# A change to a kernel

A Trainium2 kernel in raw Bass. Each change is traced through the code before it is run; then its result is given, and at the end why.

## The inputs

From the reference program:

~~~python
D_MODEL = 1024
BATCH = 1
SEQ = 512
DEPTH = 1
N_META = 16
SB_BLOCK = 128
PAD = SB_BLOCK - N_META
SB_HEADS = 8
SB_HEAD_DIM = 64
SB_WIDTH = SB_HEADS * SB_HEAD_DIM
DN_HEADS = 8
DN_HEAD_DIM = 64
DN_WIDTH = DN_HEADS * DN_HEAD_DIM
DN_CONV = 4
DN_CHUNK = 64
PEER_HEADS = 8
PEER_N_KEYS = 128
PEER_N_EXPERTS = PEER_N_KEYS * PEER_N_KEYS
PEER_QUERY_DIM = 256
PEER_HALF = PEER_QUERY_DIM // 2
PEER_TOPK = 16
PEER_TOKEN_BLOCK = 256
EPS = 1e-6
IN_SPLITS = [SB_WIDTH, SB_WIDTH, SB_WIDTH, 3 * DN_WIDTH, DN_WIDTH, DN_HEADS, DN_HEADS, D_MODEL, D_MODEL]
IN_COLS = sum(IN_SPLITS)
kernel_name = "hybrid_stickbreak_gdn_peer_block"
_drawn_inputs = setup_inputs
def setup_inputs(seed: int = 0) -> dict:
    key = jax.random.key(seed)
    ks = jax.random.split(key, 20)
    f32 = jnp.float32
    def nrm(k, shape, s):
        return jax.random.normal(k, shape, f32) * s
    dt = jnp.exp(jax.random.uniform(ks[8], (DEPTH, DN_HEADS), f32, np.log(1e-3), np.log(1e-1)))
    return {
        "x": nrm(ks[0], (BATCH, SEQ, D_MODEL), 1.0),
        "meta_tokens": nrm(ks[1], (N_META, D_MODEL), 1.0),
        "norm1_g": 1.0 + nrm(ks[2], (DEPTH, D_MODEL), 0.02),
        "w_in": nrm(ks[3], (DEPTH, D_MODEL, IN_COLS), D_MODEL ** -0.5),
        "sb_q_norm_g": 1.0 + nrm(ks[4], (DEPTH, SB_HEAD_DIM), 0.02),
        "sb_k_norm_g": 1.0 + nrm(ks[5], (DEPTH, SB_HEAD_DIM), 0.02),
        "dn_conv_w": nrm(ks[6], (DEPTH, DN_CONV, 3 * DN_WIDTH), DN_CONV ** -0.5),
        "dn_a_log": jnp.log(jax.random.uniform(ks[7], (DEPTH, DN_HEADS), f32, 1.0, 16.0)),
        "dn_dt_bias": dt + jnp.log(-jnp.expm1(-dt)),
        "dn_out_norm_g": 1.0 + nrm(ks[9], (DEPTH, DN_HEAD_DIM), 0.02),
        "w_sb_out": nrm(ks[10], (DEPTH, SB_WIDTH, D_MODEL), SB_WIDTH ** -0.5),
        "w_dn_out": nrm(ks[11], (DEPTH, DN_WIDTH, D_MODEL), DN_WIDTH ** -0.5),
        "w_o": nrm(ks[12], (DEPTH, D_MODEL, D_MODEL), D_MODEL ** -0.5),
        "norm2_g": 1.0 + nrm(ks[13], (DEPTH, D_MODEL), 0.02),
        "peer_w_q": nrm(ks[14], (DEPTH, D_MODEL, PEER_HEADS * PEER_QUERY_DIM), D_MODEL ** -0.5),
        "peer_sub_keys": nrm(ks[15], (DEPTH, 2, PEER_N_KEYS, PEER_HALF), PEER_HALF ** -0.5),
        "peer_u": nrm(ks[16], (DEPTH, PEER_N_EXPERTS, D_MODEL), D_MODEL ** -0.5),
        "peer_v": nrm(ks[17], (DEPTH, PEER_N_EXPERTS, D_MODEL), 0.5),
    }
def setup_inputs(seed=0):
    import zlib
    import numpy as np
    out = dict(_drawn_inputs(seed))
    spreads = {}
    factors = {'sb_q_norm_g': 4.344, 'sb_k_norm_g': 4.16, 'dn_out_norm_g': 2.833}
    for name, (base, spread) in spreads.items():
        noise = np.random.default_rng([zlib.crc32(name.encode()), seed]).standard_normal(out[name].shape)
        drawn = base * np.exp(spread * noise) if base else spread * noise
        out[name] = __import__('jax').numpy.asarray(drawn.astype(out[name].dtype))
    for name, factor in factors.items():
        out[name] = (out[name] * factor).astype(out[name].dtype)
    return out
~~~

## The kernel

This version passes the check below. Parts that the changes do not touch are left out, as marked.

~~~python
import itertools
import math
from contextlib import ExitStack
import concourse.bass as bass
from concourse import mybir
ALU = mybir.AluOpType
ACT = mybir.ActivationFunctionType
F32 = mybir.dt.float32
F32R = mybir.dt.float32r
F16 = mybir.dt.float16
U32 = mybir.dt.uint32
AX_X = mybir.AxisListType.X
P = 128
D = 1024
DC = D // P
META = 16
SEQ = 512
TOK = META + SEQ
NT = SEQ // P
HEADS = 8
HD = 64
PAIRS = HEADS // 2
# ... lines 23 to 26 left out
LEVELS = 7
def tile_rows(n):
    return META if n == 0 else P
def tile_cols(n):
    return (0, META) if n == 0 else (META + (n - 1) * P, META + n * P)
def both(ap, count):
    p, w = ap.shape
    return ap.rearrange("p (a w) -> p a w", a=1).broadcast_to([p, count, w])
class Turn:
    def __init__(self, eng, sem):
        self.eng, self.sem, self.base, self.count = eng, sem, 0, 0
# ... lines 38 to 40 left out
    def wait(self):
        self.eng.wait_ge(self.sem, self.base + self.count)
# ... lines 43 to 68 left out
PAIR_CHUNKS = ("dq", "dk", "dv", "z", "k", "q")
FIRST = len(PAIR_CHUNKS)
GATES_PER_PAIR = (3, 3, 3, 7)
def chunk_list():
    chunks = [(kind, 0) for kind in PAIR_CHUNKS]
    gate = 0
    for i in range(PAIRS):
        chunks += [("gate", gate + g) for g in range(GATES_PER_PAIR[i])]
        gate += GATES_PER_PAIR[i]
        if i + 1 < PAIRS:
            chunks += [(kind, i + 1) for kind in PAIR_CHUNKS]
    assert gate == GATES
    return chunks
# ... lines 82 to 87 stand in the diff
    return max([b for b in range(j) if set(chunk_banks(b)) & set(chunk_banks(j))], default=None)
ATT = [(e, kb) for e in range(2) for kb in range(NT, -1, -1)]
DIAG = [x for x in ATT if x[1] > 0]
LEVEL_TILES = [(l, n) for l in range(LEVELS) for n in range(NT + 1) if n > 0 or l < 4]
STEP_TILES = [x for x in LEVEL_TILES if x[0] > 0]
# ... lines 93 to 103 left out
class Plan:
    def __init__(self):
        room = [("start", 8), ("sums", 4), ("grow1", 3), ("sums2", 4), ("grow2", 3), ("grow3", 3), ("grow4", 3),
                ("turned", 6)]
        room += [(("kk", n), 2) for n in range(NT + 1)] + [("inverse0", 4)]
        for u, (unit, a) in enumerate(UNITS):
# ... lines 110 to 116 stand in the diff
        j, k, ended = FIRST, 0, {b: -2 for b in range(FIRST)}
        for at, (i, name, count) in enumerate(order):
            if name == "end":
# ... lines 120 to 126 stand in the diff
                k, count = k + n, count - n
                if k == DC:
                    ended[j] = at
                    if j + 2 < len(CHUNKS):
                        self.split.setdefault((i, name), []).append(j + 2)
                    if name == "end":
                        self.take.setdefault((i, name), []).append(j)
                    else:
                        self.take.setdefault(order[at + 1][:2], []).append(j)
# ... lines 136 to 141 stand in the diff
        sb = lambda name, shape, dt=F32: c["sb"](own, name, shape, dt)
        sem = lambda name: own.enter_context(nc.semaphore(name))
        def in_place(name, low_name, shape):
            with ExitStack() as raw:
                whole = c["sb"](raw, name, shape)
            return whole, sb(low_name, shape, F32R)
        c["levels"], c["iota_int"] = sb("levels", [P, LEVELS, P]), sb("iota_int", [P, P], mybir.dt.int32)
        c["conv_w"] = sb("conv_w", [P, 3, PAIRS, 4])
# ... lines 150 to 153 left out
        proj = sb("proj", [P, 4, TOK])
        qz = sb("qz", [P, 2, SEQ])
# ... lines 156 to 166 left out
        os_, zs = sb("o_raw", [P, SEQ]), sb("z_silu", [P, SEQ])
# ... lines 168 to 176 left out
        sq = norm_work[:, 0:4 * TOK].rearrange("p (s t) -> p s t", t=TOK)
        rt = norm_work[:, 4 * TOK:8 * TOK].rearrange("p (s t) -> p s t", t=TOK)
        a_ = norm_work[:, 0:2 * A_COLS].rearrange("p (e t) -> p e t", t=A_COLS)
        conv_work = sb("conv_work", [P, 4 * TOK])
        conv = conv_work[:, 0:3 * TOK].rearrange("p (w t) -> p w t", t=TOK)
        sp_ = conv_work[:, 0:2 * SEQ].rearrange("p (s t) -> p s t", t=SEQ)
        acc = conv_work[:, 2 * SEQ:4 * SEQ].rearrange("p (s t) -> p s t", t=SEQ)
        qn, kn = qz[:, 0, :], proj[:, 0, :]
        act_, act_r = in_place("conv_act", "soft_hi", [P, 3, TOK])
        kq, kq_r = in_place("kq", "later_hi", [P, NT + 1, 2, P])
# ... lines 187 to 189 left out
        egr = sb("exp_g_row", [P, NT + 1, P])
        kbg, ktl, vb = (sb(name, [P, NT + 1, P]) for name in ("kbg", "k_tail", "v_beta"))
        rows_all, rows_r = in_place("rows_all", "soft_lo", [P, 2, 2, TOK])
# ... lines 193 to 196 left out
        mtat = sb("mtat", [P, NT + 1, 2, 2, P])
        mtc, levels_c = sb("mt_blocks", [P, NT + 1, 2, HD]), sb("level_blocks", [P, LEVELS, HD])
        ml = sb("level_mt", [P, 2, NT + 1, 2, HD])
        x0 = sb("inverse", [P, NT + 1, 2, 2, HD])
        xt = sb("inverse_t", [P, NT + 1, 2, P])
        pt = sb("packed_t", [P, NT + 1, 2 * HD])
        yp, ys0 = sb("y", [P, NT + 1, 2, 2, HD // 2]), sb("y_meta", [P, 2, META])
        wt = egr
# ... lines 205 to 207 left out
        bank = own.enter_context(nc.psum_tensor("psB", [P, 8, 512], F32))
        names = """consts_ready levels_set iota_set gain_scaled x_hi x_lo squared square_used sums_ready sums_done
# ... lines 210 to 216 stand in the diff
            z_ready z_scores z_ln z_soft soft_split later_summed later_high later_ready cumulated att_exp att_out masks_ready
            att_stored pair_done o_normed o_final state_blank att_inputs state_decayed""".split()
        S = {name: sem(name) for name in names}
# ... lines 220 to 223 left out
        rows_stored, rows_loaded = c["dma_sem"]("rows_stored"), c["dma_sem"]("rows_loaded")
        gate_stored = [sem(f"gate_stored{s}") for s in range(2)]
        mixed_stored = [sem(f"mixed_stored{s}") for s in range(2)]
        act_steps, dve_steps, pool_steps = sem("act_steps"), sem("dve_steps"), sem("pool_steps")
        block = own.enter_context(nc.Block())
        small = c["small"]
# ... lines 230 to 236 stand in the diff
                   y_copied=len(STEP_TILES), x_products=len(STEP_TILES), x_updated=len(STEP_TILES), wt_ready=1,
                   wt_copied=1, v_new_ready=5, v_new_copied=5, o_ready=1, state_product=4, state_ready=4, o_copied=1,
                   o_squared=1, o_sum=1, o_log=1, o_root=1, z_ready=1, z_scores=10, z_ln=10, z_soft=10,
                   soft_split=10, later_summed=8, later_high=8, later_ready=8, cumulated=10, att_exp=10, att_out=1, att_stored=1,
                   o_normed=1, o_final=1, state_blank=1, att_inputs=1, state_decayed=1)
        inc = lambda ins, name, by=1: ins.then_inc(S[name], by)
        def waiter(eng, i):
            def wait(name, k):
                eng.wait_ge(S[name], i * PER[name] + k)
# ... lines 246 to 268 left out
        def _(sp):
# ... lines 270 to 278 left out
            def store_gate(j):
                g_no = CHUNKS[j][1]
                sp.wait_ge(S["w_taken"], j + 1)
                sp.dma_start(gates_dram[g_no], gate_out[:, g_no % 2, :]).then_inc(gate_stored[g_no % 2], 16)
            def store_mixed(i):
# ... lines 284 to 286 left out
                sp.dma_start(mixed_dram[i + PAIRS], os_[:, :]).then_inc(mixed_stored[1], 16)
            for k in range(DC):
# ... lines 289 to 292 left out
                if k == 0:
                    sp.dma_start(c["small"][:, :], ap["small"]).then_inc(smalls, 16)
                    sp.dma_start(c["conv_w"][:, :, :, :], ap["conv_w"]).then_inc(smalls, 16)
# ... lines 296 to 306 left out
            for s in range(2):
                sp.wait_ge(gate_stored[s], 16 * GATES // 2)
                sp.wait_ge(mixed_stored[s], 16 * PAIRS)
        @block.gpsimd
        def _(pool):
# ... lines 312 to 343 left out
                turn(pool.tensor_copy(levels_c[rows, :, :], c["levels"][rows, :, rows]))
            turn.wait()
            inc(nc.gpsimd.nop(), "levels_set")
            def load_rows(i):
                if i:
                    pool.wait_ge(S["decay_beta"], PER["decay_beta"] * i)
                    pool.wait_ge(S["row_exp"], PER["row_exp"] * i)
                    pool.wait_ge(S["cumulated"], PER["cumulated"] * i)
                source = rows_dram[:, 2 * i:2 * i + 2, :].rearrange("k (a e) t -> a k e t", a=1)
                pool.dma_start(rows_all[:, :, :, :], source.broadcast_to([P, 2, 2, TOK])).then_inc(rows_loaded, 16)
# ... lines 354 to 360 left out
            for i in range(PAIRS):
# ... lines 362 to 368 left out
                def level(l):
                    for n in range(NT + 1):
                        if (l, n) not in LEVEL_TILES:
# ... lines 372 to 378 stand in the diff
                                                    both(levels_c[0:r, l, 0:cols], 2), ALU.mult), "level_ready")
                level(1)
                for unit, a in UNITS:
                    if unit == "level" and a + 1 < LEVELS - 1:
                        level(a + 1)
                    if unit == "soft" and ATT[a][1] > 0:
# ... lines 385 to 388 left out
                        if kb < NT:
                            wait("later_ready", d)
# ... lines 391 to 396 left out
                        elif a == 0:
                            wait("kk_used", NT + 1)
# ... lines 399 to 406 left out
        def _(act):
# ... lines 408 to 430 left out
            turn.then(nc.scalar.activation(rcol[:, :], bank[:, 6, 32:32 + NT + 1], ACT.Ln, bias=c["eps"][:, :],
                                           scale=1.0 / D))
# ... lines 433 to 437 left out
            for t, n in enumerate((1, 2, 3, 4, 0)):
                r = tile_rows(n)
                act.wait_ge(S["v_done"], t + 1)
                inc(nc.scalar.activation(v[0:r, n, 0:MID], bank[0:r, 2 * (t % 3), 0:MID], ACT.Copy,
                                         scale=rcol[0:r, n:n + 1]), "v_first")
# ... lines 443 to 458 left out
            for i in range(PAIRS):
                wait = waiter(act, i)
                split = lambda *name: split_at(act, hi, i, name[0] if len(name) == 1 else name)
                split("start")
                if i:
                    act.wait_ge(S["pair_done"], i)
# ... lines 465 to 510 stand in the diff
                    part = decays[0:r, n, :, 1, 0:r]
# ... lines 512 to 517 stand in the diff
                for n in range(NT + 1):
                    r = tile_rows(n)
# ... lines 520 to 527 left out
                for u, (unit, a) in enumerate(UNITS):
# ... lines 529 to 552 left out
                    elif unit == "z":
# ... lines 554 to 556 left out
                        if a == 0:
                            wait("kk_used", NT + 1)
# ... lines 559 to 575 left out
                for n in range(NT + 1):
                    r = tile_rows(n)
                    wait("v_new_ready", n + 1)
                    inc(nc.scalar.activation(vns[0:r, n, :], bank[0:r, v_bank(n), 0:P], ACT.Copy), "v_new_copied")
                    split("chain", n, 0)
# ... lines 581 to 586 stand in the diff
                wait("o_log", 1)
                inc(nc.scalar.activation(rt[:, 0, 0:SEQ], rt[:, 0, 0:SEQ], ACT.Exp, scale=-0.5), "o_root")
                split("end")
        @block.vector
        def _(dve):
# ... lines 592 to 597 left out
            def take(j):
# ... lines 599 to 613 left out
                else:
                    out = qz[:, 0 if kind == "q" else 1, :]
                    if kind == "z" and i:
                        dve.wait_ge(S["z_ready"], i)
# ... lines 618 to 641 stand in the diff
                dve.wait_ge(S["squared"], k + 1)
                inc(nc.vector.scalar_tensor_tensor(out=xl[:, k, :], in0=x[:, k, :], scalar=c["gains"][:, k:k + 1],
                                                   in1=xh[:, k, :].bitcast(F32), op0=ALU.mult, op1=ALU.subtract), "x_lo")
# ... lines 645 to 677 left out
            inc(nc.vector.scalar_tensor_tensor(out=g, in0=floor[:, :, 8:16], scalar=-1.0, in1=rates, op0=ALU.mult,
                                               op1=ALU.mult), "g_ready")
# ... lines 680 to 686 stand in the diff
            turn.then(nc.vector.tensor_copy(last_g, bank[:, 1, 0:40].rearrange("p (n h) -> p n h", h=HEADS)))
# ... lines 688 to 700 stand in the diff
            for i in range(PAIRS):
                wait = waiter(dve, i)
                def at(*name):
                    name = name[0] if len(name) == 1 else name
                    if name != "end":
                        for j in PLAN.take.get((i, name), ()):
                            take(j)
                        split_at(dve, lo, i, name)
                        return
                    for j in PLAN.take.get((i, name), ()):
                        if j + 2 in PLAN.split.get((i, name), ()):
                            lo(j + 2)
                        take(j)
# ... lines 714 to 720 stand in the diff
                    h = slice(e * HD, (e + 1) * HD)
                    last = nc.vector.tensor_copy(glp[h, :], scalars[h, 5, :, 2 * i + e])
                inc(last, "state_decayed")
                at("sums")
                def grow_rows(n):
                    r = tile_rows(n)
                    for e in range(2):
                        last = nc.vector.tensor_scalar(decays[0:r, n, e, 1, 0:r], rows_all[0:r, 0, e, slice(*tile_cols(n))],
                                                       scalars[0:r, 2, n, 2 * i + e:2 * i + e + 1], 0.0,
                                                       ALU.subtract, ALU.min)
                    inc(last, "decay_arg")
                def beta_decay(n):
                    r = tile_rows(n)
                    wait("decay_exp", n + 1)
                    inc(nc.vector.tensor_tensor(
# ... lines 736 to 764 stand in the diff
                for out, src, kind in ((kbg, 4, 3), (ktl, 4, 4), (vb, 2, 1)):
                    nc.vector.tensor_tensor(
                        out[:, 1:, :].rearrange("p n (e d) -> p n e d", e=2),
                        bank[:, src, :].rearrange("p (n e d) -> p n e d", e=2, d=HD),
# ... lines 769 to 778 left out
                for n in range(NT + 1):
# ... lines 780 to 782 left out
                    inc(nc.vector.tensor_tensor(
                        mtat[0:r, n, :, 0:w, 0:r],
# ... lines 785 to 804 stand in the diff
                        for n in range(NT + 1):
# ... lines 806 to 826 left out
                    elif unit == "soft":
# ... lines 828 to 830 left out
                        if a >= 2:
                            wait("cumulated", a - 1)
                            wait("later_ready", len([x for x in ATT[:a - 1] if x[1] > 0]))
# ... lines 834 to 845 left out
                    at("unit", u)
                wait("x_updated", len(STEP_TILES))
                for e in range(2):
# ... lines 849 to 854 stand in the diff
                        wait("state_product", n + 1)
                        if n == 0:
                            inc(nc.vector.tensor_copy(state[:, 1, :], bank[:, 3, 0:P]), "state_ready")
                        else:
                            wait("state_ready", n)
# ... lines 860 to 870 stand in the diff
                wait("o_normed", 1)
                wait("z_ready", 1)
                inc(nc.vector.tensor_tensor(os_[:, :], os_[:, :], zs[:, :], ALU.mult), "o_final")
# ... lines 874 to 877 left out
        def _(pe):
            mm = nc.tensor.matmul
# ... lines 880 to 885 stand in the diff
                        pe.wait_ge(S["w_taken"], before + 1)
# ... lines 887 to 944 left out
            for i in range(PAIRS):
                wait = waiter(pe, i)
                half = lambda e: slice(e * HD, (e + 1) * HD)
                def fill(*name):
                    for j, k0, k1 in PLAN.steps.get((i, name[0] if len(name) == 1 else name), ()):
                        for k in range(k0, k1):
                            step(j, k)
                def square_sums(s):
# ... lines 953 to 972 stand in the diff
                    nc.tensor.transpose(bank[:, 4, (n - 1) * P:n * P], kq[:, n, 0, :], c["ident"][:, :])
                    nc.tensor.transpose(bank[:, 2, (n - 1) * P:n * P], act_[:, 2, lo:hi], c["ident"][:, :])
                nc.tensor.transpose(bank[0:META, 5, 0:P], kq[:, 0, 0, 0:META], c["ident"][:, :])
                inc(nc.tensor.transpose(bank[0:META, 5, P:2 * P], act_[:, 2, 0:META], c["ident"][:, :]), "transposed")
                fill("turned")
                wait("kv_ready", 1)
                for n in range(NT + 1):
                    r, w = tile_rows(n), 2 if n else 1
                    if n >= 2:
                        wait("kk_used", n - 1)
# ... lines 983 to 987 left out
                for n in range(NT + 1):
# ... lines 989 to 991 left out
                    wait("xt_ready", n + 1)
# ... lines 993 to 997 left out
                for u, (unit, a) in enumerate(UNITS):
                    tiles = [n for n in range(NT + 1) if (a, n) in STEP_TILES]
                    if unit == "level":
                        for n in tiles:
                            t, r = STEP_TILES.index((a, n)), tile_rows(n)
                            if a < LEVELS - 1:
                                wait("level_ready", MASKED_TILES.index((a, n)) + 1)
                            if a == 1:
                                wait("x_ready", NT + 1)
                            else:
                                wait("x_updated", STEP_TILES.index((a - 1, n)) + 1)
# ... lines 1009 to 1034 left out
                    elif unit == "products":
                        for n in tiles:
# ... lines 1037 to 1041 left out
                            for e in range(2 if n == 0 else 0):
                                blocks = lambda w: made[0:r, (2 * w + e) * r // 2:(2 * w + e + 1) * r // 2].rearrange(
# ... lines 1044 to 1056 left out
                    elif unit == "z":
                        e, kb = ATT[a]
                        r, q0 = tile_rows(kb), first_query(kb)
# ... lines 1060 to 1065 stand in the diff
                                  skip_group_check=True)
                        if kb:
# ... lines 1068 to 1072 left out
                    elif unit == "cum":
# ... lines 1074 to 1080 left out
                        if kb < NT:
                            later = q0 + P if kb else 0
                            wait("later_ready", DIAG.index(ATT[a - 1]) + 1)
# ... lines 1084 to 1116 left out
                for n in range(NT + 1):
# ... lines 1118 to 1138 left out
                    if n:
                        for e in range(2):
                            last = mm(bank[half(e), 1, (n - 1) * P:n * P], vns[:, n, half(e)], mtat[:, n, e, 1, :],
                                      start=False, stop=True, skip_group_check=True)
# ... lines 1143 to 1148 stand in the diff
FEW = P
TILE_DOTS = 25
# ... lines 1151 to 1159 left out
BLOCK = 64
# ... lines 1161 to 1167 left out
HALF_ROWS = KEYS * BLOCK
# ... lines 1169 to 1172 left out
MIX, OUT, QUERY, U, V = 0, DC, 2 * DC, 4 * DC, 4 * DC + KEYS
def back(nc, c, ap, mix_gates, mixed, acts_dram, gates_dram, out):
    R = 4
    N = KEYS
    u_rows, v_dram = ap["peer_u_rows"], ap["peer_v"]
    with ExitStack() as own:
        sb = lambda name, shape, dt=F32: c["sb"](own, name, shape, dt)
        sem = lambda name: own.enter_context(nc.semaphore(name))
        h = sb("h", [P, DC, SEQ])
        xh, xl = sb("x2h", [P, DC, MANY], F32R), sb("x2l", [P, DC, MANY], F32R)
        raw = sb("raw", [P, R, D])
# ... lines 1184 to 1190 left out
        with ExitStack() as two:
# ... lines 1192 to 1194 left out
            sq, sq_sum = c["sb"](two, "h_squares", [P, 2, SEQ]), c["sb"](two, "h_square_sum", [P, SEQ])
# ... lines 1196 to 1214 left out
        at = 0
# ... lines 1216 to 1226 left out
        rows = [shared[:, b * HALF_ROWS:(b + 1) * HALF_ROWS].rearrange("p (j t) -> p j t", t=BLOCK) for b in range(2)]
# ... lines 1228 to 1268 left out
        S = {n: sem("e_" + n) for n in names}
        block = own.enter_context(nc.Block())
        @block.sync
        def _(sp):
            def load(s):
                r = s % R
                place = raw[:, r, :].rearrange("p (c i) -> p c i", i=P)
                if s >= V:
                    source, place = v_dram[chunk_at(s - V)], raw[:, r, :]
# ... lines 1278 to 1283 left out
                sp.dma_start(place, source).then_inc(loaded[r], 16)
# ... lines 1285 to 1290 left out
            def store_rows(b, part):
# ... lines 1292 to 1294 left out
                sp.dma_start(gates_dram[:, b, keys_of, :], rows[b % 2][:, keys_of, :]).then_inc(rows_stored[b % 2], 16)
# ... lines 1296 to 1335 left out
        def _(act):
            def hi(s):
# ... lines 1338 to 1340 left out
                nc.scalar.activation(wh[:, s % R, :], raw[:, s % R, :], ACT.Copy).then_inc(S["hi_done"], 1)
# ... lines 1342 to 1347 left out
            def square(m):
# ... lines 1349 to 1351 left out
                nc.scalar.activation(sq[:, m % 2, :] if m else sq_sum[:, :], h[:, m, :],
                                     ACT.Square).then_inc(S["h_squared"], 1)
                nc.scalar.activation(oh[:, m, :], h[:, m, :], ACT.Copy, scale=gain2(m)).then_inc(S["hg_hi"], 1)
# ... lines 1355 to 1366 left out
            def exponents(i):
                act.wait_ge(S["shifted"], i + 1)
                nc.scalar.activation(picked[:, 2, :], picked[:, 2, :], ACT.Exp).then_inc(S["exped"], 1)
            def move(p):
                b, n = divmod(p, PER_BLOCK)
                for g in range(2):
# ... lines 1373 to 1376 left out
                    nc.scalar.activation(rows[b % 2][:, :, t0:t0 + 4].rearrange("p j t -> p t j"),
                                         ps[:, 4 + g, :].rearrange("p (t j) -> p t j", j=KEYS), ACT.Copy,
                                         scale=1.0 / 4096).then_inc(S["gates_moved"], 1)
# ... lines 1380 to 1403 left out
            nc.scalar.activation(rstd[:, :], ps[:, 0, :], ACT.Ln, bias=c["eps"][:, :],
                                 scale=1.0 / D).then_inc(S["root_log"], 1)
            act.wait_ge(S["root_log"], 1)
            nc.scalar.activation(rstd[:, :], rstd[:, :], ACT.Exp, scale=-0.5).then_inc(S["rooted"], 1)
# ... lines 1408 to 1436 left out
        def _(pool):
# ... lines 1438 to 1444 left out
            def low(s):
                pool.wait_ge(S["lo_done"], s)
                pool.wait_ge(S["hi_done"], s + 1)
                nc.gpsimd.tensor_tensor(wl[:, s % R, :], raw[:, s % R, :], wh[:, s % R, :].bitcast(F32),
                                        ALU.subtract).then_inc(S["lo_done"], 1)
# ... lines 1450 to 1455 left out
            for m in range(DC):
                if m >= 2:
                    pool.wait_ge(S["h_ready"], m - 1)
                pool.dma_start(x[:, m % 2, :], ap["xT"][m][:, META:]).then_inc(x_loaded[m % 2], 16)
# ... lines 1460 to 1476 left out
        def _(dve):
            v = nc.vector
            def low(s):
                dve.wait_ge(S["hi_done"], s + 1)
                v.tensor_tensor(wl[:, s % R, :], raw[:, s % R, :], wh[:, s % R, :].bitcast(F32),
                                ALU.subtract).then_inc(S["lo_done"], 1)
            def mixed_row(k):
                dve.wait_ge(S["mixed_hi"], k + 1)
                v.tensor_tensor(ol[:, k, :], mixer_out[:, k, :], oh[:, k, :].bitcast(F32),
                                ALU.subtract).then_inc(S["mixed_lo"], 1)
            def mix_row(m):
                dve.wait_ge(S["mix_hi"], m + 1)
                v.tensor_tensor(ml_[:, m, :], parts[:, m % 2, 0, :], mh_[:, m, :].bitcast(F32),
                                ALU.subtract).then_inc(S["mix_lo"], 1)
            def gate(m):
# ... lines 1492 to 1497 left out
                v.tensor_tensor(parts[:, m % 2, 0, :], parts[:, m % 2, 0, :], parts[:, m % 2, 1, :],
                                ALU.add).then_inc(S["mix_ready"], 1)
            def residual(m):
                dve.wait_ge(S["chunk_used"], OUT + m + 1)
                dve.wait_ge(x_loaded[m % 2], 16 * (m // 2 + 1))
                v.tensor_tensor(h[:, m, :], x[:, m % 2, :], ps[:, 4 + m % 2, :], ALU.add).then_inc(S["h_ready"], 1)
# ... lines 1504 to 1507 left out
                v.scalar_tensor_tensor(out=ol[:, m, :], in0=h[:, m, :], scalar=gain2(m), in1=oh[:, m, :].bitcast(F32),
                                       op0=ALU.mult, op1=ALU.subtract).then_inc(S["hg_lo"], 1)
            def sum_squares(m):
# ... lines 1511 to 1513 left out
                v.tensor_tensor(sq_sum[:, :], sq_sum[:, :], sq[:, m % 2, :], ALU.add).then_inc(S["h_summed"], 1)
# ... lines 1515 to 1520 left out
            def norm_low(k):
                dve.wait_ge(S["x_hi"], k + 1)
                v.tensor_tensor(xl[:, k, :], normed[:, k % 2, FEW:], xh[:, k, :].bitcast(F32),
                                ALU.subtract).then_inc(S["x_lo"], 1)
# ... lines 1525 to 1536 left out
            count = 0
            def step(last):
# ... lines 1539 to 1541 left out
                dve.wait_ge(S["route_steps"], count)
# ... lines 1543 to 1815 left out
            def turn(i):
                pe.wait_ge(S["picked_ready"], i + 1)
                if i >= 2:
                    pe.wait_ge(S["taken"], i - 1)
                for k in range(3):
                    last = nc.tensor.transpose(ps[:, TURN_BANK, k * P:(k + 1) * P], picked[:, k, :], c["ident"][:, :])
                last.then_inc(S["turned"], 1)
# ... lines 1823 to 1851 left out
                        nc.tensor.matmul(ps[:, m, 0:FEW], few_y[:, m * P:(m + 1) * P], c["ident"][:, :], start=False,
                                         stop=True, skip_group_check=True).then_inc(S["y_done"], 1)
# ... lines 1854 to 1898 left out
def layouts(inputs):
# ... lines 1900 to 1902 left out
    def chunks(m):
        rows, cols = m.shape
# ... lines 1905 to 1939 left out
~~~

## The check

Each version is built for the chip and then run in the instruction-level simulator with its race detector on. The run must end, and the outputs must be finite and agree with the reference within bounds. A version can fail by a data race, a semaphore race, a deadlock, NaN or inf, wrong values, a read of memory that it has not written, or a refusal by the build. The simulator fills memory that was never written with NaN and refuses most reads of bytes that still belong to an earlier tile.

## Change 1, to the kernel above

~~~diff
--- before.py
+++ after.py
@@ -82,6 +82,8 @@
 CHUNKS = chunk_list()
 def chunk_banks(j):
     if CHUNKS[j][0] in PROJ_ROWS:
+        if j >= FIRST and CHUNKS[j][0] == "dq":
+            return (0, 1)
         return (4, 5) if j < FIRST and j % 2 else (6, 7)
     return (6 + j % 2,)
 def last_in_banks(j):
@@ -110,7 +112,7 @@
             room += [(("level", a), 2)] if unit == "level" else []
             room += [(("unit", u), 1 if unit == "cum" and UNITS[u + 1][0] == "z" else 0)]
         room += [("wt", 4)]
-        room += [(("chain", n, s), 4) for n in range(NT + 1) for s in range(2)] + [("end", 4)]
+        room += [(("chain", n, s), 4) for n in range(NT + 1) for s in range(2)] + [("onorm", 2), ("end", 4)]
         self.steps, self.split, self.take = {}, {}, {}
         quota = [FIRST + sum(GATES_PER_PAIR[:i + 1]) + FIRST * min(i + 1, PAIRS - 1) for i in range(PAIRS)]
         order = [(i, name, count) for i in range(PAIRS) for name, count in room]
@@ -120,7 +122,8 @@
                 count = 8 * len(CHUNKS)
             while count and j < quota[i]:
                 before = last_in_banks(j)
-                if k == 0 and ended[before] + 2 > at and not (name == "end" and ended[before] + 1 == at):
+                if k == 0 and before is not None and ended[before] + 2 > at and not (
+                        name == "end" and ended[before] + 1 == at):
                     break
                 n = min(count, DC - k)
                 self.steps.setdefault((i, name), []).append((j, k, k + n))
@@ -136,6 +139,8 @@
                     j, k = j + 1, 0
             assert name != "end" or j == quota[i], (i, j, quota[i])
         self.pair_of_end = {b: order[at][0] if at >= 0 else -1 for b, at in ended.items()}
+META_BANK = {1: 5, 3: 4}
+CONVOLVED_AT = {"wt": (0, 6), 0: (6, 7), 1: (7, 9), 2: (9, 11), 3: (11, 12)}
 PLAN = Plan()
 def front(nc, c, ap, gates_dram, mixed_dram, rows_dram):
     with ExitStack() as own:
@@ -210,7 +215,7 @@
             norm_logs norm_roots v_hi v_lo v_done v_first v_second ba_shifted ba_soft g_ready G_done G_taken tail_args
             exps_done scalars_done rate_done
             w_hi w_lo w_used w_taken
-            convolved silued squares norm_sums logs roots qk_ready transposed
+            convolved silued squares blocks_ready norm_sums logs roots qk_ready transposed
             kv_ready rows_turned rows_copied decay_arg decay_beta row_exp decay_exp decay_masked kk kk_used
             first_level qd_ready level_ready xt_ready x_transposed x_ready y_ready y_copied x_products x_updated wt_ready
             wt_copied v_new_ready v_new_copied o_ready state_product state_ready o_copied o_squared o_sum o_log o_root
@@ -230,7 +235,7 @@
         gq, gk, gdn = small[:, 16:17], small[:, 17:18], small[:, 18:19]
         a_log, dt_bias = small[:, 0:8], small[:, 8:16]
         g, beta, G, neg_beta_exp, tail, last_g = (scalars[:, k, :, :] for k in range(6))
-        PER = dict(convolved=3, silued=3, squares=4, norm_sums=4, logs=4, roots=4,
+        PER = dict(convolved=3, blocks_ready=5, silued=3, squares=4, norm_sums=4, logs=4, roots=4,
                    qk_ready=1, transposed=1, kv_ready=1, decay_arg=5, decay_beta=5,
                    row_exp=1, decay_exp=5, decay_masked=5, kk=5, kk_used=5, first_level=5, qd_ready=1,
                    level_ready=len(MASKED_TILES), xt_ready=5, x_transposed=5, x_ready=5, y_ready=len(STEP_TILES),
@@ -372,7 +377,7 @@
                             continue
                         r = tile_rows(n)
                         cols = min(r, HD)
-                        wait("xt_ready", n + 1)
+                        wait("blocks_ready", n + 1)
                         if l >= 3:
                             wait("y_ready", STEP_TILES.index((l - 2, n)) + 1)
                         inc(nc.gpsimd.tensor_tensor(ml[0:r, l % 2, n, :, 0:cols], mtc[0:r, n, :, 0:cols],
@@ -465,46 +470,37 @@
                 chunk_of = lambda kind: CHUNKS.index((kind, i)) + 1
                 def logs(s):
                     wait("norm_sums", s + 1)
-                    scale = 1.0 / HD if s < 2 else 1.0
+                    scale = 1.0 if s < 2 else 1.0 / HD
                     last = nc.scalar.activation(rt[:, s, META:], bank[:, s, :], ACT.Ln, bias=c["eps"][:, :], scale=scale)
                     if s % 2:
-                        at = META * (s // 2)
-                        last = nc.scalar.activation(rt[:, s, 0:META], bank[:, 5, at:at + META], ACT.Ln,
+                        last = nc.scalar.activation(rt[:, s, 0:META], bank[:, META_BANK[s], 0:META], ACT.Ln,
                                                     bias=c["eps"][:, :], scale=scale)
                     inc(last, "logs")
                 def inverse_root(s):
                     lo = 0 if s % 2 else META
                     wait("logs", s + 1)
                     inc(nc.scalar.activation(rt[:, s, lo:], rt[:, s, lo:], ACT.Exp, scale=-0.5), "roots")
+                for w in range(3):
+                    wait("convolved", w + 1)
+                    inc(nc.scalar.activation(act_[:, w, :], conv[:, w, :], ACT.Silu), "silued")
+                act.wait_ge(S["w_taken"], chunk_of("z"))
+                inc(nc.scalar.activation(zs[:, :], qz[:, 1, :], ACT.Silu), "z_ready")
+                nc.scalar.preload_act_table_set("natural_log_exp_and_others")
+                wait("silued", 2)
+                for w in range(2):
+                    inc(nc.scalar.activation(sq[:, w, :], act_[:, w, :], ACT.Square), "squares")
                 act.wait_ge(S["w_taken"], chunk_of("q"))
-                inc(nc.scalar.activation(sq[:, 0, META:], qz[:, 0, :], ACT.Square), "squares")
-                inc(nc.scalar.activation(sq[:, 1, :], proj[:, 0, :], ACT.Square), "squares")
+                inc(nc.scalar.activation(sq[:, 2, META:], qz[:, 0, :], ACT.Square), "squares")
+                inc(nc.scalar.activation(sq[:, 3, :], proj[:, 0, :], ACT.Square), "squares")
+                split("sums")
+                split("grow1")
                 logs(0)
                 logs(1)
                 inverse_root(0)
                 inverse_root(1)
-                split("sums")
-                for w in range(3):
-                    wait("convolved", w + 1)
-                    inc(nc.scalar.activation(act_[:, w, :], conv[:, w, :], ACT.Silu), "silued")
-                wait("silued", 2)
-                for w in range(2):
-                    inc(nc.scalar.activation(sq[:, 2 + w, :], act_[:, w, :], ACT.Square), "squares")
-                act.wait_ge(S["w_taken"], chunk_of("z"))
-                inc(nc.scalar.activation(zs[:, :], qz[:, 1, :], ACT.Silu), "z_ready")
-                nc.scalar.preload_act_table_set("natural_log_exp_and_others")
-                split("grow1")
                 logs(2)
                 logs(3)
-                inverse_root(2)
-                inverse_root(3)
                 split("sums2")
-                act.wait_ge(rows_loaded, 16 * (i + 1))
-                for e in range(2):
-                    h = slice(e * HD, (e + 1) * HD)
-                    last = nc.scalar.activation(egr[h, 1:, :], rows_all[h, 0, e, META:].rearrange("p (n t) -> p n t", t=P),
-                                                ACT.Exp)
-                inc(last, "row_exp")
                 for n in range(NT + 1):
                     r = tile_rows(n)
                     wait("decay_arg", n + 1)
@@ -512,6 +508,14 @@
                     inc(nc.scalar.activation(part, part, ACT.Exp), "decay_exp")
                     if n >= 2:
                         split(f"grow{n}")
+                act.wait_ge(rows_loaded, 16 * (i + 1))
+                for e in range(2):
+                    h = slice(e * HD, (e + 1) * HD)
+                    last = nc.scalar.activation(egr[h, 1:, :], rows_all[h, 0, e, META:].rearrange("p (n t) -> p n t", t=P),
+                                                ACT.Exp)
+                inc(last, "row_exp")
+                inverse_root(2)
+                inverse_root(3)
                 split("turned")
                 for n in range(NT + 1):
                     split("kk", n)
@@ -581,6 +585,7 @@
                     split("chain", n, 1)
                 wait("o_copied", 1)
                 inc(nc.scalar.activation(sq[:, 0, 0:SEQ], os_[:, :], ACT.Square), "o_squared")
+                split("onorm")
                 wait("o_sum", 1)
                 inc(nc.scalar.activation(rt[:, 0, 0:SEQ], bank[:, 3, :], ACT.Ln, bias=c["eps"][:, :],
                                          scale=1.0 / HD), "o_log")
@@ -618,24 +623,26 @@
                     if kind == "q" and i:
                         dve.wait_ge(S["z_scores"], 10 * i)
                 inc(nc.vector.tensor_tensor(out, bank[:, banks[0], :], rstd[:, META:], ALU.mult), "w_taken")
-            def convolve(i, ws):
-                done = {}
-                for j in range(3, -1, -1):
-                    for w in ws:
-                        raw, s = proj[:, w + 1, :], 3 - j
-                        tap = c["conv_w"][:, w, i, j:j + 1]
-                        if s == 0:
-                            dve.wait_ge(S["w_taken"], CHUNKS.index((("dq", "dk", "dv")[w], i)) + 1)
-                            turn(nc.vector.tensor_scalar(conv[:, w, :], raw, tap, None, ALU.mult))
-                        else:
-                            dve.wait_ge(dve_steps, done[w])
-                            last = nc.vector.scalar_tensor_tensor(out=conv[:, w, s:], in0=raw[:, 0:TOK - s], scalar=tap,
-                                                                  in1=conv[:, w, s:], op0=ALU.mult, op1=ALU.add)
-                            if j == 0:
-                                inc(last, "convolved")
-                            else:
-                                turn(last)
-                        done[w] = turn.count
+            tap_done = {}
+            def convolve_tap(i, s, w):
+                raw, j = proj[:, w + 1, :], 3 - s
+                tap = c["conv_w"][:, w, i, j:j + 1]
+                if s == 0:
+                    dve.wait_ge(S["w_taken"], CHUNKS.index((("dq", "dk", "dv")[w], i)) + 1)
+                    turn(nc.vector.tensor_scalar(conv[:, w, :], raw, tap, None, ALU.mult))
+                else:
+                    dve.wait_ge(dve_steps, tap_done[w])
+                    last = nc.vector.scalar_tensor_tensor(out=conv[:, w, s:], in0=raw[:, 0:TOK - s], scalar=tap,
+                                                          in1=conv[:, w, s:], op0=ALU.mult, op1=ALU.add)
+                    if j == 0:
+                        inc(last, "convolved")
+                    else:
+                        turn(last)
+                tap_done[w] = turn.count
+            def convolve_next(i, place):
+                if i + 1 < PAIRS and place in CONVOLVED_AT:
+                    for k in range(*CONVOLVED_AT[place]):
+                        convolve_tap(i + 1, k // 3, k % 3)
             dve.wait_ge(smalls, 48)
             for k in range(DC):
                 dve.wait_ge(S["x_hi"], k + 1)
@@ -680,7 +687,8 @@
             lo(2)
             dve.wait_ge(S["norm_roots"], 2)
             take(0)
-            convolve(0, [0])
+            for s in range(4):
+                convolve_tap(0, s, 0)
             lo(3)
             dve.wait_ge(S["G_done"], 1)
             turn(nc.vector.tensor_copy(G, bank[:, 0, 0:40].rearrange("p (n h) -> p n h", h=HEADS)))
@@ -688,13 +696,15 @@
             turn.then(nc.vector.tensor_tensor(tail, last_g, G, ALU.subtract))
             inc(nc.vector.tensor_scalar(tail, tail, 0.0, None, ALU.min), "tail_args")
             take(1)
-            convolve(0, [1])
+            for s in range(4):
+                convolve_tap(0, s, 1)
             dve.wait_ge(S["exps_done"], 1)
             inc(nc.vector.scalar_tensor_tensor(out=neg_beta_exp, in0=exp_g[:, :, :], scalar=-1.0, in1=beta, op0=ALU.mult,
                                                op1=ALU.mult), "scalars_done")
             lo(4)
             take(2)
-            convolve(0, [2])
+            for s in range(4):
+                convolve_tap(0, s, 2)
             for j in range(3, FIRST):
                 lo(j + 2)
                 take(j)
@@ -714,7 +724,6 @@
                 at("start")
                 if i:
                     dve.wait_ge(S["pair_done"], i)
-                    convolve(i, [0, 1, 2])
                 else:
                     dve.wait_ge(S["scalars_done"], 1)
                 for e in range(2):
@@ -736,29 +745,23 @@
                         decays[0:r, n, :, 0, 0:r], rows_all[0:r, 1, :, slice(*tile_cols(n))],
                         decays[0:r, n, :, 1, 0:r], ALU.mult), "decay_beta")
                 dve.wait_ge(rows_loaded, 16 * (i + 1))
-                grow_rows(0)
-                grow_rows(1)
+                for n in range(NT + 1):
+                    grow_rows(n)
                 at("grow1")
-                dve.wait_ge(S["w_taken"], CHUNKS.index(("q", i)) + 1)
                 wait("roots", 2)
-                nc.vector.scalar_tensor_tensor(out=qn, in0=qn, scalar=gq, in1=rt[:, 0, META:], op0=ALU.mult,
-                                               op1=ALU.mult)
-                inc(nc.vector.scalar_tensor_tensor(out=kn, in0=kn, scalar=gk, in1=rt[:, 1, :], op0=ALU.mult,
-                                                   op1=ALU.mult), "att_inputs")
-                wait("roots", 4)
                 tiles = lambda t: t.rearrange("p (n c) -> p n c", c=P)
                 nc.vector.scalar_tensor_tensor(out=kq[:, 1:, 1, :], in0=tiles(act_[:, 0, META:]), scalar=HD ** -0.5,
-                                               in1=tiles(rt[:, 2, META:]), op0=ALU.mult, op1=ALU.mult)
-                nc.vector.tensor_tensor(kq[:, 1:, 0, :], tiles(act_[:, 1, META:]), tiles(rt[:, 3, META:]), ALU.mult)
-                inc(nc.vector.tensor_tensor(kq[:, 0, 0, 0:META], act_[:, 1, 0:META], rt[:, 3, 0:META], ALU.mult),
+                                               in1=tiles(rt[:, 0, META:]), op0=ALU.mult, op1=ALU.mult)
+                nc.vector.tensor_tensor(kq[:, 1:, 0, :], tiles(act_[:, 1, META:]), tiles(rt[:, 1, META:]), ALU.mult)
+                inc(nc.vector.tensor_tensor(kq[:, 0, 0, 0:META], act_[:, 1, 0:META], rt[:, 1, 0:META], ALU.mult),
                     "qk_ready")
                 at("sums2")
                 for n in range(2, NT + 1):
                     beta_decay(n - 2)
-                    grow_rows(n)
                     at(f"grow{n}")
                 beta_decay(NT - 1)
                 beta_decay(NT)
+                wait("qk_ready", 1)
                 wait("row_exp", 1)
                 inc(nc.vector.tensor_tensor(qd[:, 1:, :], kq[:, 1:, 1, :], egr[:, 1:, :], ALU.mult), "qd_ready")
                 wait("transposed", 1)
@@ -785,20 +788,29 @@
                         bank[0:r, kk_bank(n):kk_bank(n) + 2, 0:w * r].rearrange("p e (w c) -> p e w c", w=w),
                         decays[0:r, n, :, 0:w, 0:r], ALU.mult), "kk_used")
                     at("kk", n)
+                for n in range(NT + 2):
+                    if n <= NT:
+                        r = tile_rows(n)
+                        wait("kk_used", n + 1)
+                        if n == 0 and i == 0:
+                            dve.wait_ge(S["levels_set"], 1)
+                        inc(nc.vector.tensor_tensor(xt[0:r, n, :, 0:r], mtat[0:r, n, :, 0, 0:r],
+                                                    both(c["levels"][0:r, 0, 0:r], 2), ALU.mult), "first_level")
+                    if n >= 1:
+                        r = tile_rows(n - 1)
+                        wait("first_level", n)
+                        inc(nc.vector.tensor_tensor(xt[0:r, n - 1, :, 0:r], both(c["ident"][0:r, 0:r], 2),
+                                                    xt[0:r, n - 1, :, 0:r], ALU.subtract), "xt_ready")
+                dve.wait_ge(S["w_taken"], CHUNKS.index(("q", i)) + 1)
+                wait("roots", 4)
+                nc.vector.scalar_tensor_tensor(out=qn, in0=qn, scalar=gq, in1=rt[:, 2, META:], op0=ALU.mult,
+                                               op1=ALU.mult)
+                inc(nc.vector.scalar_tensor_tensor(out=kn, in0=kn, scalar=gk, in1=rt[:, 3, :], op0=ALU.mult,
+                                                   op1=ALU.mult), "att_inputs")
                 for n in range(NT + 1):
-                    r = tile_rows(n)
-                    wait("kk_used", n + 1)
                     for rows in halves if n else [slice(0, META)]:
-                        nc.vector.tensor_copy(mtc[rows, n, :, 0:rows.stop - rows.start], mtat[rows, n, :, 0, rows])
-                    if n == 0 and i == 0:
-                        dve.wait_ge(S["levels_set"], 1)
-                    inc(nc.vector.tensor_tensor(xt[0:r, n, :, 0:r], mtat[0:r, n, :, 0, 0:r],
-                                                both(c["levels"][0:r, 0, 0:r], 2), ALU.mult), "first_level")
-                for n in range(NT + 1):
-                    r = tile_rows(n)
-                    wait("first_level", n + 1)
-                    inc(nc.vector.tensor_tensor(xt[0:r, n, :, 0:r], both(c["ident"][0:r, 0:r], 2),
-                                                xt[0:r, n, :, 0:r], ALU.subtract), "xt_ready")
+                        last = nc.vector.tensor_copy(mtc[rows, n, :, 0:rows.stop - rows.start], mtat[rows, n, :, 0, rows])
+                    inc(last, "blocks_ready")
                 at("inverse0")
                 for u, (unit, a) in enumerate(UNITS):
                     if unit == "products":
@@ -849,6 +861,8 @@
                     last = nc.vector.memset(bank[e * HD:(e + 1) * HD, 3, (1 - e) * HD:(2 - e) * HD], 0.0)
                 inc(last, "state_blank")
                 at("wt")
+                wait("later_ready", len(DIAG))
+                convolve_next(i, "wt")
                 for n in range(NT + 1):
                     at("chain", n, 0)
                     if n < NT:
@@ -860,11 +874,13 @@
                             inc(nc.vector.scalar_tensor_tensor(out=state[:, n + 1, :], in0=state[:, n, :],
                                                                scalar=glp[:, n:n + 1], in1=bank[:, 3, 0:P], op0=ALU.mult,
                                                                op1=ALU.add), "state_ready")
+                    convolve_next(i, n)
                     at("chain", n, 1)
                 wait("o_ready", 1)
                 if i:
                     dve.wait_ge(mixed_stored[1], 16 * i)
                 inc(nc.vector.tensor_copy(os_[:, :], bank[:, 1, :]), "o_copied")
+                at("onorm")
                 wait("o_root", 1)
                 inc(nc.vector.scalar_tensor_tensor(out=os_[:, :], in0=os_[:, :], scalar=gdn, in1=rt[:, 0, 0:SEQ],
                                                    op0=ALU.mult, op1=ALU.mult), "o_normed")
@@ -880,6 +896,8 @@
             def step(j, k):
                 r, banks = j % FRONT_RING, chunk_banks(j)
                 if k == 0:
+                    if j >= FIRST and CHUNKS[j][0] == "dq":
+                        pe.wait_ge(S["logs"], PER["logs"] * (CHUNKS[j][1] - 1) + 2)
                     pe.wait_ge(S["w_lo"], j + 1)
                     before = last_in_banks(j)
                     if before is not None:
@@ -953,20 +971,18 @@
                     wait("squares", s + 1)
                     last = mm(bank[:, s, :], c["blocks"][:, :], sq[:, s, META:], start=True, stop=True)
                     if s % 2:
-                        at = META * (s // 2)
-                        last = mm(bank[:, 5, at:at + META], c["blocks"][:, :], sq[:, s, 0:META], start=True, stop=True)
+                        last = mm(bank[:, META_BANK[s], 0:META], c["blocks"][:, :], sq[:, s, 0:META], start=True, stop=True)
                     inc(last, "norm_sums")
                 fill("start")
-                square_sums(0)
-                square_sums(1)
+                for s in range(4):
+                    square_sums(s)
                 fill("sums")
                 fill("grow1")
-                square_sums(2)
-                square_sums(3)
                 fill("sums2")
                 for n in range(2, NT + 1):
                     fill(f"grow{n}")
                 wait("qk_ready", 1)
+                wait("logs", 4)
                 wait("silued", 3)
                 for n in range(1, NT + 1):
                     lo, hi = tile_cols(n)
@@ -1060,6 +1076,8 @@
                         lo, hi = tile_cols(kb)
                         if a == 0:
                             wait("att_inputs", 1)
+                            if i + 1 < PAIRS:
+                                pe.wait_ge(S["w_taken"], CHUNKS.index(("dq", i + 1)) + 1)
                         if a >= 2:
                             wait("att_exp", a - 1)
                         last = mm(bank[0:r, a % 2, q0:], kn[half(e), lo:hi], qn[half(e), q0:], start=True, stop=False,
@@ -1143,6 +1161,7 @@
                         if n == NT:
                             inc(last, "o_ready")
                     fill("chain", n, 1)
+                fill("onorm")
                 wait("o_squared", 1)
                 inc(mm(bank[:, 3, :], c["blocks"][:, :], sq[:, 0, 0:SEQ], start=True, stop=True), "o_sum")
                 fill("end")
~~~

### Trace

1. The hunks, in order.
 - `chunk_banks`: "dq" chunks from `FIRST` on move from PSUM banks (6,7) to (0,1).
 - `Plan`: a room ("onorm", 2) is added, and `before is None` is allowed.
 - `META_BANK`, `CONVOLVED_AT` and the semaphore `blocks_ready` (5 per pair) are new. Pool's `level` waits on it.
 - ACT: silu and z silu come first. The squares become dq, dk, q, k in slots 0..3, the 1/HD scale swaps, and `row_exp` and roots 2,3 move later.
 - DVE: `convolve_tap` and `convolve_next` run pair i+1's taps inside pair i. `att_inputs` and the `mtc` copies move after `xt_ready`, and all `grow_rows` come before grow1.
 - PE: dq waits on `logs`, the four `square_sums` run together, the transposes wait `logs` 4, and z a=0 waits dq's `w_taken`.

2. Scale and slot swap. Slots 0 and 1 hold `act_[:, w, :]` squares with scale 1.0; slots 2 and 3 hold q and k with `1.0 / HD`. `kq` now multiplies by `rt[:, 0..1]`, and `qn`, `kn` by `rt[:, 2..3]`. Slot 2 fills only `META:`, and for even s only `META:` is summed, logged and rooted; `qn` reads `rt[:, 2, META:]`. Slot 3 is whole, its first 16 columns coming through `META_BANK[3]` = 4. Every byte has a writer under the new index.

3. PSUM in `square_sums`. s=1 writes bank 5 and s=3 writes bank 4. Could pair 0's preloop chunks (odd j on banks 4,5) still be unread? The last is q, j=5. Its take reads `bank[:, banks[0], :]`, which is bank 4. s=3 needs `squares` 4, which ACT issues after `act.wait_ge(S["w_taken"], chunk_of("q"))`. s=1 needs `squares` 2, issued after three silus and so after `convolved` 3, which follows the take of dk. z and q take no meta columns in the printed branch. Later, the transposes overwrite banks 4, 2 and 5; `wait("logs", 4)` covers those readers. Closed.

4. ACT order inside a pair. Squares wait `silued` 2, the engine's own producer. `logs(0..3)` wait on sums that PE issues before `fill("sums")`, so no cycle runs through `split("sums")` or `split("grow1")`. `decay_exp` 1..5 need `decay_arg` 1..5, all issued before `at("grow1")`. DVE's `wait("roots", 2)` is met by `inverse_root(0)` and `(1)` before `split("sums2")`. `row_exp` comes later, but DVE needs it only at `qd`, after `beta_decay(NT)`, which needs only `decay_exp` 5. The new `wait("qk_ready", 1)` covers the read of `kq`. No cycle.

5. Plan by hand for pair 0, positions start=0 ... turned=7, kk0=8 ... kk4=12, inverse0=13.
 - Gate 6 takes 8 steps at 0. Gate 7 takes 4+3+1 and ends at 3. Gate 8 takes 3+3+2 and ends at 5.
 - dq (j=9) has `before` None: one step at 5, 3 at 6, 4 at 7; it ends at 7, and its take falls at ("kk",0).
 - dk (j=10) starts at 7: 2+2+2+2, ending at 10. dv has `before`=10, so it may start at 12: 2 at kk4, 4 at inverse0, 2 in the next nonzero room.
 PE's first dq step waits `PER["logs"] * (1 - 1) + 2`, that is 2: pair 0's logs of banks 0 and 1. Pairs 1 and 2 give 6 and 10. Right phase; ACT reaches these logs before `split("sums2")`, which prepares dq, so no hang.

6. Who else touches banks 0 and 1 while dq sits there, grow3 to kk0? The printed transposes use 4, 2 and 5. z uses `a % 2`, and its a=0 now waits dq's `w_taken`; DVE performs that take at kk0, long before z's partners. The banks of `kk_bank` and of the `xt` transposes are on omitted lines. Nothing printed puts them on 0 or 1.

7. `convolve_next`. Does DVE wait on its own future `w_taken` at "wt"? Step 5 takes dv shortly after inverse0, far before "wt". Tap counts: 0..5, 6, 7..8, 9..10, 11 make 12 with no repeat. k=9,10,11 are s=3 for w=0,1,2, so `convolved` rises in the order ACT waits. s=1..3 wait `dve_steps` for the same w's previous tap. Pair 0 runs all taps preloop. Pair 3 is excluded by `i + 1 < PAIRS`.

8. The memory of `conv`: `conv_work[:, 0:3*TOK]` covers columns 0..1583, overlapping `sp_` (0..1023) and `acc` (1024..2047). Are they still read? `wait("later_ready", len(DIAG))` waits for all 8 later tiles. The last soft tile, a=9, is consumed by DVE's own soft unit, ahead of DVE's wait for the last `x_updated` before "wt". ACT's next conv access is pair i+1's silu, after `pair_done`. Closed on the printed code; the bodies of soft and later are omitted.

9. `norm_work` aliasing: does `a_` overwrite `rt[:, 2..3]` while `att_inputs` reads them? `a_` is written by `att_exp`, after z, and z a=0 waits `att_inputs`, which is on the last of two DVE operations on the strictly FIFO queue. `wait("roots", 4)` orders the roots before. The in-place q and k squares on ACT precede roots 4. Closed.

10. `mtc`, `xt`. The merged loop n=0..5 waits `kk_used` 5 at n=4, before the `mtc` copies. `first_level` n is issued before the wait for n. `blocks_ready` rises 5 times, matching `PER`; pool waits n+1. The previous pair's reads of `mtc` ended before `pair_done`. The new operands are SBUF on DVE, legal.

11. Earlier chunks: could k or q of pair i+1 be taken before the current z scores end? q's take waits `z_scores` 10·i, so a take before DVE's soft unit a=7 would lock. Unit rooms are 1 only after a cum followed by z, plus 2 per level: at most 2·6 + 9 = 21. dv needs 2, z 8, k 8, leaving at most 3 for q, so q ends in "wt" or chain. k could end near the last unit rooms; `UNITS` and the k branch of `take` are omitted, so this stays a risk without a printed failure.

12. "onorm": ACT splits, DVE calls `at`, PE fills, at matching places, all before `o_sum`. PE's steps precede its wait `o_squared`, which ACT issues before `split("onorm")`. No cycle.

13. Weighing. No printed line yields a fault. The riskiest new access is dq in banks 0 and 1, closed by `pe.wait_ge(S["logs"], ...)` in front and z's `w_taken` wait behind. Pool's side of the conv overlap is closed by the `later_ready` wait. What remains rests on unseen lines: `kk_bank`, and the place of k's take, where a deadlock would be the likeliest failure. The forecast is a pass.

Verdict before the run: it passes the check (chance of passing: 70 in 100).

### Result

The version passed the check. It also gave the right result on a Trainium2 chip.

## Why change 1 passed

A near version failed with a data race:

~~~text
RaceCondition: Single-core race (core 0)
READ(kq) without proper synchronization with prior op WRITE(kq) which is DVE instruction #84, but this READ is only synchronized with DVE instructions through #83.
Prior Instruction I-2274 : DVE TensorScalarPtr wait:S[roots]>=2 out=[dt.float32@kq_set+384:[[1280, 128], [256, 4], [1, 128]]] in=[dt.float32@conv_act_set+16:[[1584, 128], [1, 512]], 0.125, dt.float32@norm_work_set+2128:[[4224, 128], [1, 512]]] op0=AluOpType.mult reverse0=False op1=AluOpType.mult reverse1=False apply_transpose=False is_tensor_scalar_addr=False is_scalar_tensor_tensor=True is_tensor_tensor_scan=False negate_second_output=False 
[cut]
~~~

From that version to this one:

~~~diff
--- before.py
+++ after.py
@@ -762,4 +762,5 @@
                 beta_decay(NT - 1)
                 beta_decay(NT)
+                wait("qk_ready", 1)
                 wait("row_exp", 1)
                 inc(nc.vector.tensor_tensor(qd[:, 1:, :], kq[:, 1:, 1, :], egr[:, 1:, :], ALU.mult), "qd_ready")
~~~

The easiest place to break was the move of every `grow_rows(n)` ahead of the `kq` writes.

In the kernel before the change, `grow_rows(n)` for n=2..4 stood after `qk_ready`. So `beta_decay(NT)`, through `wait("decay_exp", n + 1)`, waited for an ACT operation that itself waited for a `decay_arg` increment issued after the `kq` writes. That indirectly ordered the read of `kq` in `qd`.

Now all five `decay_arg` increments precede those writes. `row_exp` follows `decay_exp` on ACT and needs only `rows_loaded`, so neither wait covers `kq`. The line `wait("qk_ready", 1)` does: its increment is on the last of the three `kq` operations.

The near version differs only by lacking that line. Its message names the DVE write with scalar 0.125 at `kq_set+384`, which is `kq[:, 1:, 1, :]` (256 + 128), as instruction #84, with the reader synchronised only through #83. The reader is cut off; likely it is `qd`, since PE's transposes wait for `qk_ready`.

The rule comes from the message: DVE program order alone is not synchronisation. The Trainium skill's Vector engine page agrees that a same-engine read after write needs a semaphore, yet says one intervening DVE operation also removes the stale read. Here several stand between, and no chip run of the version without the line is shown, so harm on a chip is not established.

The trace in hindsight. The forecast was right. Step 4 decided it: "The new `wait("qk_ready", 1)` covers the read of `kq`". It did not say that the moved `grow_rows` made this wait necessary, and step 13 ranked the dq banks as riskiest instead.

Step 9 is false in "in-place q and k squares": they are written to `sq[:, 2, META:]` and `sq[:, 3, :]`, from `qz` and `proj`; the in-place operations are the later `qn` and `kn` products on DVE. Step 3 is unsupported in "which is bank 4": `PROJ_ROWS` is left out, and since q is written to `qz` and not to `proj`, `return (6 + j % 2,)` most likely gives it bank 7, which leaves the step's conclusion standing.

Steps 6, 8, 9 and 11 rested partly on left-out lines: `kk_bank`, the soft bodies, the `att_exp` writes, and `UNITS`. The pass shows that the checker found no race or deadlock there.

To carry over. When a reorder moves semaphore-raising instructions ahead of a write, check whether a later read of that write on the same engine was ordered only through those increments, and whether a direct wait on the write now stands before it.
